# A change to a kernel

A Trainium2 kernel in raw Bass. Each change is traced through the code before it is run; then its result is given, and at the end why.

## The inputs

From the reference program:

~~~python
D_MODEL = 2048
BATCH = 1
SEQ = 256
DEPTH = 2
CHUNK = 64
N_MIXERS = 2
N_A = (DEPTH + N_MIXERS - 1) // N_MIXERS
N_B = DEPTH // N_MIXERS
NORM_EPS = 1e-6
SGU_BLOCK = 128
SGU_WIDTH = 2 * D_MODEL
SGU_GROUPS = 16
SGU_GROUP_DIM = SGU_WIDTH // SGU_GROUPS
MLA_HEADS = 16
Q_LORA_RANK = 448
KV_LORA_RANK = 512
QK_NOPE_DIM = 128
QK_ROPE_DIM = 64
V_HEAD_DIM = 128
MLA_WIDTH = MLA_HEADS * V_HEAD_DIM
ROPE_THETA = 10000.0
Q_BLOCK = 128
N_MIXERS_2 = 3
HEAD_DIM = 64
ROPE_DIM = HEAD_DIM // 4
ROPE_THETA_2 = 500000.0
NORM_EPS_2 = 1e-5
A_HEADS = D_MODEL // HEAD_DIM
A_KV_HEADS = A_HEADS // 8
A_GROUP = A_HEADS // A_KV_HEADS
A_WIDTH = A_HEADS * HEAD_DIM
A_KV_WIDTH = A_KV_HEADS * HEAD_DIM
A_IN = 2 * A_WIDTH + 2 * A_KV_WIDTH
A_WINDOW = 128
A_QBLOCK = 128
B_HEADS = D_MODEL // HEAD_DIM
B_KV_GROUPS = 4
B_GROUP = B_HEADS // B_KV_GROUPS
B_WIDTH = B_HEADS * HEAD_DIM
B_KV_WIDTH = B_KV_GROUPS * HEAD_DIM
B_N_BRANCH = 3
CMP_BLOCK = 32
CMP_STRIDE = 16
SLC_BLOCK = 64
def setup_inputs(seed=0):
    out = dict(first_inputs(seed))
    for name, value in second_inputs(seed + 1).items():
        if name != "x":
            out[name + "_2"] = value
    return out
def setup_inputs(seed=0):
    import zlib
    import numpy as np
    out = dict(_drawn_inputs(seed))
    spreads = {}
    factors = {'ada_b': 2.928,
     'sgu_norm_g': 5.804,
     'sgu_b_s': 4.799,
     'mla_q_norm_g': 8.0,
     'mla_kv_norm_g': 3.65,
     'norm_w_2': 8.0,
     'final_norm_w_2': 7.806,
     'a_sinks_2': 4.903,
     'b_cmp_k_pos_2': 8.0,
     'b_cmp_v_pos_2': 16.032}
    for name, (base, spread) in spreads.items():
        noise = np.random.default_rng([zlib.crc32(name.encode()), seed]).standard_normal(out[name].shape)
        drawn = base * np.exp(spread * noise) if base else spread * noise
        out[name] = __import__('jax').numpy.asarray(drawn.astype(out[name].dtype))
    for name, factor in factors.items():
        out[name] = (out[name] * factor).astype(out[name].dtype)
    return out
~~~

## The kernel

This version passes the check below. Parts that the changes do not touch are left out, as marked.

~~~python
from contextlib import ExitStack
import numpy as np
import concourse.bass as bass
from concourse import mybir
from concourse.alu_op_type import AluOpType as ALU
F32 = mybir.dt.float32
F32R = mybir.dt.float32r
I32 = mybir.dt.int32
ACT = mybir.ActivationFunctionType
AX = mybir.AxisListType.X
ds = bass.ds
P = 128
S = 256
TB = S // P
D = 2048
KT = D // P
NB = 512
CHUNK_KT = 4
SPLIT_KT = 2
RING = 4
CPB = KT // CHUNK_KT
SCPB = KT // SPLIT_KT
# ... lines 23 to 25 left out
SGU_G = 16
SGU_GD = SGU_W // SGU_G
# ... lines 28 to 32 left out
QL_P = QL // 4
HPP = 2
HD = 64
NKV = 4
HG = 8
HW = HG * HD
RD = 8
SCALE2 = float(HD) ** -0.5
NCMP = (S - 32) // 16 + 1
CL, CS, CH = 32, 16, 256
ADA_C = 512
ADA_N = D // ADA_C
NEG = -1e30
SCW = 3 * P
STAGES = 5
CONST_COLS = {"ident": P,  "mask_chunk": SCW, "mask_causal": SCW, "mask_window": SCW,
# ... lines 49 to 55 stand in the diff
        out[name] = (at, n)
        at += n
    return out, at
CONST_AT, CONST_N = offsets(CONST_COLS)
VEC_AT, VEC_N = offsets(VEC_COLS)
def shape_constants():
    q, k = np.arange(P)[:, None], np.arange(P)[None, :]
    f = np.float32
    add = lambda ok: np.where(ok, 0.0, NEG).astype(f)
    zero = np.zeros((P, P), f)
    chunk = add(k // 64 <= q // 64)
    causal = add(k <= q)
    out = {"ident": np.eye(P, dtype=f),
# ... lines 69 to 84 left out
    return np.ascontiguousarray(np.concatenate([out[n] for n in CONST_COLS], 1).astype(f))
def build(nc, T, stages=STAGES):
    es = ExitStack()
    with es:
        def sb(name, cols, dt=F32):
            return es.enter_context(nc.sbuf_tensor(name, [P, cols], dt))
        def sem(name):
            return es.enter_context(nc.semaphore(name))
        def sb_both(name, cols):
            at = -(-nc.sbuf_base // 32) * 32
# ... lines 95 to 99 left out
        reg_w, reg_w_r = sb_both("reg_w", RING * CHUNK_KT * NB)
        reg_raw = sb("reg_raw", RING * SPLIT_KT * NB)
        reg_c = sb("reg_c", 10465)
# ... lines 103 to 105 left out
        ps = es.enter_context(nc.psum_tensor("ps", [P, 8, NB], F32))
# ... lines 107 to 125 left out
        gate_g = sb("gate_g", D)
        def cst(name, lo=0, n=None):
            at, w = CONST_AT[name]
            return cst_sb[:, at + lo:at + lo + (w - lo if n is None else n)]
        def vec(name, lo=0, n=None):
            at, w = VEC_AT[name]
            return vec_sb[:, at + lo:at + lo + (w - lo if n is None else n)]
# ... lines 133 to 137 left out
        ident = cst("ident")
# ... lines 139 to 185 left out
        cols = lambda reg, lo, n: reg[:, lo:lo + n]
        tn = lambda ap: ap.rearrange("p (t n) -> p t n", t=TB)
        raw = [tn(cols(reg_c, m * 1024, 1024)) for m in range(3)]
# ... lines 189 to 191 left out
        o_grp = tn(cols(reg_c, 7168, 1024))
        prob4 = [cols(reg_c, 8192 + m * SCW, SCW) for m in range(4)]
        kT_grp = [cols(reg_c, 9728 + m * S, S) for m in range(2)]
        scr = reg_a[:, TB * D:]
        probT2 = [cols(scr, m * SCW, SCW) for m in range(2)]
        o_tmp = tn(cols(scr, 768, 1024))
        rope2_t = [cols(scr, 1792 + m * 128, 128) for m in range(4)]
        p_cmp = cols(scr, 2304, TB * HG * NCMP)
        pT_cmp = cols(scr, 2544, S).rearrange("p (t n) -> p t n", t=TB)
        v_bd = cols(scr, 2800, HW)
        gates = tn(cols(scr, 3312, TB * 96))
        kcmp_all = cols(scr, 3504, NKV * NCMP)
        kcmp_grp = cols(scr, 3564, NCMP)
# ... lines 205 to 214 stand in the diff
        red = sm(TB * RD)
        turns = sm(TB * RD)
        cos2 = sm(TB * RD)
        sin2 = sm(TB * RD)
        sinks = sm(NKV * HG)
        sink_grp = sm(HG)
# ... lines 221 to 231 left out
        w_full = [sem(f"w_full{s}") for s in range(RING)]
        raw_full = [sem(f"raw_full{s}") for s in range(RING)]
        hi_done = sem("hi_done")
        lo_done = sem("lo_done")
        w_used = sem("w_used")
# ... lines 237 to 240 left out
        proj_free = sem("proj_free")
# ... lines 242 to 300 left out
        w2_in = sem("w2_in")
# ... lines 302 to 335 left out
        cmp_exp = sem("cmp_exp")
        cmp_turned = sem("cmp_turned")
        cmp_copied = sem("cmp_copied")
        vbd_done = sem("vbd_done")
        cmp_pv = sem("cmp_pv")
# ... lines 341 to 346 stand in the diff
        cmp_kv = sem("cmp_kv")
        gates_done = sem("gates_done")
        ysq_done = sem("ysq_done")
        chunk_base, block_base, chunks_per, split_base, whole_base = {}, {}, {}, {}, {}
        c_at = b_at = s_at = 0
        for name, blocks, chunks, split in (
# ... lines 353 to 363 stand in the diff
            assert c_at % RING == 0
        def x_final(idx, b):
            if idx <= 2:
                return x_blk, 4 * (idx - 1) + b + 1
            return proj_free, block_base[("a_out", "b_out")[idx - 3]] + b + 1
        more_after = {"sgu_out": stages >= 2, "mla_out": stages >= 3, "a_out": stages >= 4}
        def block_done(name, b):
            return (b + 1) * chunks_per[name] + chunk_base[name]
        def filled(c_base, c):
            return 16 * (c_base // RING + c // RING + 1)
        def filled_at(c_base, c, j):
            if isinstance(c, int):
                return filled(c_base, c + j)
# ... lines 377 to 381 left out
        def _(sp):
            sp.dma_start(cst_sb[:, :], T["consts"]).then_inc(consts_in, 16)
            sp.dma_start(vec_sb[:, :], T["vecs"]).then_inc(consts_in, 16)
            sp.dma_start(x_sb, T["x"][0].rearrange("(t p) n -> p t n", p=P)).then_inc(x_in, 16)
            def chunk(c, src, rows=P, slot=None, dst=None):
                sp.wait_ge(w_used, c - RING + 1)
                if dst is None:
                    dst = ring[0:rows, slot, :, 0:src.shape[-1]]
                    src = src.rearrange("(k p) n -> p k n", p=rows)
                sp.dma_start(dst, src).then_inc(w_full[slot], 16)
            def raw_chunk(name, c, src, slot, first=False):
                if not first:
                    sp.wait_ge(lo_done, c + (split_base[name] - RING + 1))
                sp.dma_start(raw_ring[:, slot, :, 0:src.shape[-1]], src.rearrange("(k p) n -> p k n", p=P)
                             ).then_inc(raw_full[slot], 16)
            def stream(name, n0, n1, w, col0, cpb=SCPB, width=NB):
                def body(n):
                    for j in range(cpb):
                        raw_chunk(name, cpb * n + j, w[j * 256:(j + 1) * 256, ds(col0 + n * NB, width)], j % RING)
                if n1 - n0 == 1:
                    body(n0)
# ... lines 403 to 412 stand in the diff
            def ada0_tile(t, us, first=False):
                for u in us:
                    for m in range(2):
                        q = 2 * u + m
                        if not first:
                            sp.wait_ge(ada0_used, 4 * t + q - 3)
                        sp.dma_start(ada0_buf[:, q, :], T["ada_w"][0][ds((2 * t + u) * P, P), m * D:(m + 1) * D]
                                     ).then_inc(ada0_full[q], 16)
            ada0_tile(0, range(2), first=True)
            with sp.Fori(1, KT // 2) as t:
                ada0_tile(t, range(2))
            sp.dma_start(pos_i[:, :], T["pos"]).then_inc(pos_in, 16)
            sp.dma_start(sinks, T["a_sinks_2"][0:1, :].to_broadcast([P, NKV * HG])).then_inc(sinks_in, 16)
# ... lines 426 to 428 left out
            def uz_block(n):
                if not (isinstance(n, int) and n == 0):
                    sp.wait_ge(mix_done, n)
                sp.dma_start(w_cur, T["w_s"][:, ds(n * GPB * P, GPB * P)].rearrange("p (g n) -> p g n", g=GPB)
                             ).then_inc(wcur_in, 16)
                for part in range(2):
                    if part:
                        if not (isinstance(n, int) and n == 0):
                            sp.wait_ge(y_done, n)
# ... lines 438 to 446 left out
            if stages >= 2:
                stream("mla_in", 0, 6, T["mla_w_in"][0], 0)
                with sp.Fori(0, 4) as i:
                    for u in range(2):
                        pair = 2 * i + u
                        chunk(chunk_base["mla_heads"] + 2 * pair, T["mla_w_uq"][0][:, ds(pair * HPP * QKD, HPP * QKD)],
                              rows=QL_P, slot=2 * u)
                        chunk(chunk_base["mla_heads"] + 2 * pair + 1,
                              T["mla_w_ukv"][0][:, ds(pair * NB, NB)], slot=2 * u + 1)
                stream("mla_out", 0, 4, T["mla_w_out"][0], 0)
            if stages >= 3:
                w = T["a_w_in_2"][0]
                stream("a_kvz", 0, 5, w, D)
                stream_whole("a_q", w)
                stream("a_out", 0, 4, T["a_w_out_2"][0], 0)
            if stages >= 4:
                w = T["b_w_in_2"][0]
                stream("b_kv", 0, 3, w, D)
                stream("b_kv", 3, 4, w, D, width=96)
                stream("b_z", 0, 4, w, D + 6 * NKV * HD + 96)
                w2 = T["b_cmp_k_w2_2"][0].rearrange("(k p) n -> p k n", p=P)
# ... lines 468 to 479 stand in the diff
            for tb in range(TB):
                if stages == 5:
                    sp.wait_ge(out_ready, tb + 1)
                sp.dma_start(T["out"][0][tb * P:(tb + 1) * P, :], (x_sb if stages < 5 else y_sb)[:, tb, :]
                             ).then_inc(out_in, 16)
            sp.wait_ge(out_in, 16 * TB)
        ADA_STAGES = ((0, 2 * D, 1), (1, 0, 0), (1, D, 1), (1, 2 * D, 0))
        @block.gpsimd
        def _(pool):
            pool.memset(ones[:, :], 1.0).then_inc(ones_set, 1)
            def ada_chunks(stage, t):
                layer, col, _ = ADA_STAGES[stage]
                T_ = t + KT * stage
# ... lines 493 to 499 left out
            def init_acc(half, layer, col):
# ... lines 501 to 504 left out
                pool.dma_start(acc[0:1, :], T["ada_b"][layer:layer + 1, col:col + D]).then_inc(acc_init, 16)
            init_acc(0, 0, 0)
            init_acc(1, 0, D)
            pool.dma_start(gate_g[:, :], T["post_g"][0:1, :].to_broadcast([P, D])).then_inc(postg_in, 16)
# ... lines 509 to 519 left out
            pool.wait_ge(w_used, block_done("sgu_uz", 15))
            pool.dma_start(x_sgu, T["x"][0].rearrange("(t p) n -> p t n", p=P)).then_inc(x_back, 16)
            if stages >= 2:
                pool.wait_ge(proj_free, block_base["sgu_out"] + 4)
                pool.dma_start(gate_g[:, :], T["post_g"][1:2, :].to_broadcast([P, D])).then_inc(postg_in, 16)
            if stages >= 5:
                pool.wait_ge(w_used, block_done("b_q", NKV - 1))
# ... lines 527 to 530 left out
        def _(pe):
            pe.wait_ge(consts_in, 32)
            pe.wait_ge(ones_set, 1)
            def gemm_k(k, lhs, bank, c_base, c, n_k, width=NB, rows=P):
                j = k // CHUNK_KT
                slot = (c_base + c + j) % RING if isinstance(c, int) else j % RING
                if k % CHUNK_KT == 0:
                    pe.wait_ge(w_full[slot], filled_at(c_base, c, j))
# ... lines 539 to 541 left out
                if k % CHUNK_KT == CHUNK_KT - 1:
                    mm.then_inc(w_used, 1)
# ... lines 544 to 546 left out
            def gemm_split(hi, lo, bank, name, c, n_k=KT, width=NB, norm=None):
                for k in range(n_k):
                    j = k // SPLIT_KT
                    if k % SPLIT_KT == 0:
                        pe.wait_ge(lo_done, c + (split_base[name] + j + 1))
# ... lines 552 to 559 left out
                    if k % SPLIT_KT == SPLIT_KT - 1:
                        mm.then_inc(w_used, 1)
# ... lines 562 to 603 left out
            for bank in range(2):
                pe.wait_ge(xT_free[bank], KT // 4)
# ... lines 606 to 647 left out
            if stages >= 2:
# ... lines 649 to 660 left out
                for bank in range(2):
                    pe.wait_ge(xT_free[bank], 2 * KT // 4)
# ... lines 663 to 666 left out
                for k in range(4):
                    for tb in range(TB):
                        at = (k % 2) * S + tb * P
# ... lines 670 to 684 left out
                def gemm_k4(k, lhs, bank, pair, slot, width, rows):
                    if k == 0:
                        pe.wait_ge(w_full[slot], pair_filled(pair))
# ... lines 688 to 690 left out
                    if k == 3:
                        mm.then_inc(w_used, 1)
# ... lines 693 to 695 left out
                def heads(i, par, last=False):
# ... lines 697 to 701 left out
                    for h in range(HPP):
                        for tb in range(TB):
                            at = h * S + tb * P
                            mm = pe.transpose(ps[:, 6, at:at + P], q_sb[par][:, tb, h * QKD:h * QKD + NOPE], ident)
                    mm.then_inc(turned_q, 1)
                    for h in range(HPP):
                        for tb in range(TB):
                            at = h * S + tb * P
# ... lines 710 to 713 left out
                    for h in range(HPP):
                        for tb in range(TB):
                            at = h * S + tb * P
# ... lines 717 to 742 left out
                    for h in range(HPP):
                        v = lambda tb: kv_sb[par][:, tb, h * S + NOPE:(h + 1) * S]
                        at = h * S
# ... lines 746 to 753 left out
                    for h in range(HPP):
                        for tb in range(TB):
                            at = h * S + tb * P
# ... lines 757 to 774 left out
            def kvz(m):
# ... lines 776 to 794 left out
                for br in range(m.branches):
# ... lines 796 to 799 left out
                    for g in range(NKV):
                        for tb in range(TB):
                            at = (g % 2) * S + tb * P
                            mm = pe.transpose(ps[:, 4 + g // 2, at:at + P], k_dup[br][:, tb, g * P:(g + 1) * P], ident)
                    mm.then_inc(m.k_turned, 1)
                if m.branches == 2:
                    for c in range(2):
                        if c:
                            pe.wait_ge(c_copied, 1)
# ... lines 809 to 847 stand in the diff
                is_b = m.branches == 2
                def rows(h):
                    return slice((h % 2) * HD, (h % 2 + 1) * HD)
                def scores(g, u):
                    h, br = u % HG, u // HG
                    pe.wait_ge(m.max_done, NU * g + u + 1)
                    for tb in range(TB):
                        mm = pe.matmul(ps[:, 2 + u % 2, tb * P:tb * P + (tb + 1) * P],
                                       qT_grp[rows(h), h // 2, tb * P:(tb + 1) * P],
                                       kT_grp[br][rows(h), 0:(tb + 1) * P], start=True, stop=True)
# ... lines 858 to 865 left out
                def pv(g, u):
                    h, br = u % HG, u // HG
                    pe.wait_ge(m.ptc_dve if u % 2 else m.ptc_act, (NU // 2) * g + u // 2 + 2)
                    if h == 0:
                        pe.wait_ge(m.o_read, m.reads * (g + 1) + br + is_b)
                    src = raw[br + is_b]
# ... lines 872 to 877 left out
                def group(g, last=False):
                    pe.wait_ge(m.q_roped, g + 1)
                    for bank in range(2):
                        pe.wait_ge((m.ptc_act, m.ptc_dve)[bank], (NU // 2) * g + 1)
# ... lines 882 to 898 left out
                    if is_b:
# ... lines 900 to 902 left out
                        for tb in range(TB):
                            for h in range(HG):
                                at = (tb * HG // 2 + h // 2) * NCMP
# ... lines 906 to 924 left out
                    for u in range(NU):
# ... lines 926 to 928 left out
                        next_queries(1 if is_b and u < 14 else 3 if u < 4 else 2 if u < 6 else 0)
# ... lines 930 to 932 left out
                    for bank in range(2):
                        for j in range(2):
                            for tb in range(TB):
                                pair = 2 * bank + j
                                mm = pe.transpose(ps[:, 4 + bank, j * S + tb * P:j * S + (tb + 1) * P],
                                                  o_grp[:, tb, pair * P:(pair + 1) * P], ident)
                        mm.then_inc(m.ogt_done, 1)
                pe.wait_ge(proj_free, b0)
                for q in range(4):
# ... lines 942 to 947 stand in the diff
                pe.wait_ge(m.ogc_done, NKV + 1)
            for m, idx in ((ma, 2), (mb, 3)):
                if m is not None:
                    norm_start(idx)
# ... lines 952 to 958 stand in the diff
        def _(act):
            act_n = [0]
            def norm_stats(idx):
                if idx == 0:
                    act.wait_ge(x_in, 16)
# ... lines 964 to 980 left out
            def split_chunk(name, c, j):
                g, slot = chunk_base[name], j % RING
                act.wait_ge(raw_full[slot], filled_at(split_base[name], c, j))
                if not (isinstance(c, int) and g + c + j < RING):
                    act.wait_ge(w_used, c + (g + j - RING + 1))
                act.activation(split_ring[:, slot, 0], raw_ring[:, slot], ACT.Copy).then_inc(hi_done, 1)
# ... lines 987 to 989 left out
            def hT_copies(idx, name):
                if idx < 2:
                    act.wait_ge(aff_ready, idx + 1)
                for kp in range(KT // 2):
                    act.wait_ge(xT_done, idx * KT // 2 + kp + 1)
                    for k in (2 * kp, 2 * kp + 1):
                        src = ps[:, 6 + kp % 2, (k % 2) * S:(k % 2 + 1) * S]
# ... lines 997 to 1006 left out
            act.activation(cond, vec("c"), ACT.Silu).then_inc(cond_done, 1)
# ... lines 1008 to 1011 left out
            def v_blocks(i, first=False):
                for u in range(2):
                    splits("sgu_v", 2 * SCPB * i + SCPB * u, start=HT_NEXT if first and not u else LEAD)
                    act.wait_ge(w_used, block_done("sgu_v", 2 * i + u))
# ... lines 1016 to 1027 left out
            def uz(n, first=False):
# ... lines 1029 to 1032 left out
                act.wait_ge(w_used, block_done("sgu_uz", 2 * n))
# ... lines 1034 to 1037 left out
                act.wait_ge(w_used, block_done("sgu_uz", 2 * n + 1))
# ... lines 1039 to 1044 left out
            def square_blocks(name):
                n = chunks_per[name]
                for b in range(4):
                    splits(name, n * b, n, more=b < 3 or more_after[name])
                    act.wait_ge(w_used, block_done(name, b))
# ... lines 1050 to 1059 left out
            if stages >= 2:
                hT_copies(1, "mla_in")
                for b in range(2):
                    splits("mla_in", SCPB * b, start=LEAD if b else HT_NEXT)
                    act.wait_ge(w_used, block_done("mla_in", b))
# ... lines 1065 to 1075 left out
                for b in range(4):
                    if b:
                        splits("mla_in", (b + 2) * SCPB, more=b < 3)
                    act.wait_ge(w_used, block_done("mla_in", b + 2))
# ... lines 1080 to 1087 left out
                def q_copy(p, par):
                    act.wait_ge(w_used, c0 + 2 * p + 1)
                    act.activation(q_sb[par], ps[:, 0:2, 0:HPP * QKD], ACT.Copy).then_inc(proj_free, 1)
                def kv_copy(p, par):
                    act.wait_ge(w_used, c0 + 2 * p + 2)
                    act.activation(kv_sb[par], ps[:, 2:4, :], ACT.Copy).then_inc(proj_free, 1)
                def heads(i, par, last=False):
# ... lines 1095 to 1112 left out
                    act.activation(probT[0], ps[:, 6, 0:SCW], ACT.Copy).then_inc(ptc_act, 1)
# ... lines 1114 to 1116 left out
                    act.activation(oT_mla[0][:, ds(HPP * p, HPP), :], ps[:, 5, :].rearrange("p (h s) -> p h s", h=HPP),
                                   ACT.Copy).then_inc(ogc_up, 1)
# ... lines 1119 to 1137 left out
            def kvz(m):
                if m.branches == 1:
                    splits("a_kvz", 0, start=HT_NEXT)
                    act.wait_ge(w_used, block_done("a_kvz", 0))
                    act.activation(raw[0], ps[:, 0:2, :], ACT.Copy).then_inc(proj_free, 1)
                    z_name, z_at = "a_kvz", 1
                else:
# ... lines 1145 to 1150 stand in the diff
                    act.activation(gates, ps[:, 2:4, 0:96], ACT.Sigmoid).then_inc(proj_free, 1)
                    z_name, z_at = "b_z", 0
                def z_block(b):
                    splits(z_name, SCPB * (b + z_at), more=b < 3)
                    act.wait_ge(w_used, block_done(z_name, b + z_at))
                    bank = 2 * ((b + z_at) % 2)
                    act.activation(z_sb[:, :, b * NB:(b + 1) * NB], ps[:, bank:bank + 2, :], ACT.Silu
                                   ).then_inc(proj_free, 1)
                z_block(0)
                z_block(1)
                for br in range(m.branches):
                    act.wait_ge(m.k_turned, br + 1)
                    act.activation(kT_all[br][:, 0:2, :], ps[:, 4, :].rearrange("p (g s) -> p g s", g=2), ACT.Copy
                                   ).then_inc(m.kT_act, 1)
                if m.branches == 2:
# ... lines 1166 to 1182 stand in the diff
                def q_copy(g):
                    act.wait_ge(w_used, block_done(name, g))
                    act.activation(q_grp, ps[:, 0:2, :], ACT.Copy).then_inc(proj_free, 1)
                def exps(g, u):
                    h, br = u % HG, u // HG
                    act.wait_ge(m.max_done, 2 + NU * g + u + 1)
# ... lines 1189 to 1194 left out
                def group(g, last=False):
# ... lines 1196 to 1204 left out
                    if is_b:
                        act.wait_ge(cmp_turned, g + 1)
                        act.activation(pT_cmp[0:HG * NCMP], ps[0:HG * NCMP, 7, 0:S].rearrange("p (t n) -> p t n", t=TB),
                                       ACT.Copy).then_inc(cmp_copied, 1)
                    for u in range(NU):
                        if u % 2 == 0:
                            act.wait_ge(m.pt_done, 4 + NU * g + u + 1)
                            act.wait_ge(m.pv_done, NU * g + u + 1)
                            act.activation(probT2[0], ps[:, 4, 0:SCW], ACT.Copy).then_inc(m.ptc_act, 1)
# ... lines 1214 to 1251 left out
        def _(dve):
            steps = [0]
            def link(ins):
                steps[0] += 1
                ins.then_inc(dve_step, 1)
                dve.wait_ge(dve_step, steps[0])
# ... lines 1258 to 1264 left out
            def norm_x(idx, eps, final=False):
                dve.wait_ge(ssq_done, idx + 1)
                link(dve.tensor_reduce(rms[:, 0:TB], xsq.rearrange("p (t b) -> p t b", t=TB), AX, ALU.add))
                dve.tensor_scalar(rms[:, 0:TB], rms[:, 0:TB], 1.0 / D, eps, ALU.mult, ALU.add).then_inc(ms_done, 1)
# ... lines 1269 to 1279 left out
            def split_chunk(name, c, j):
                slot = j % RING
                dve.wait_ge(hi_done, c + (split_base[name] + j + 1))
                dve.tensor_tensor(split_ring[:, slot, 1], raw_ring[:, slot], split_ring[:, slot, 0].bitcast(F32),
                                  ALU.subtract).then_inc(lo_done, 1)
            def splits(name, c, n=SCPB, more=True, between=(), start=LEAD):
                between = list(between)
# ... lines 1287 to 1291 left out
            def hT_copies(idx, name):
                for kp in range(KT // 2):
                    dve.wait_ge(hT_up, idx * KT // 2 + kp + 1)
                    pair = slice(2 * kp, 2 * kp + 2)
                    src = lambda k: ps[:, 6 + kp % 2, (k % 2) * S:(k % 2 + 1) * S]
# ... lines 1297 to 1312 left out
            def ada_gemv0(t, us, first=False):
                for u in us:
                    for m in range(2):
# ... lines 1316 to 1320 left out
                        dve.scalar_tensor_tensor(out=acc, in0=ada0_buf[:, q, :], scalar=cond[:, ds(2 * t + u, 1)],
                                                 in1=acc, op0=ALU.mult, op1=ALU.add).then_inc(ada0_used, 1)
            def ada_gemv(stage, t):
                T_, half = t + KT * stage, ADA_STAGES[stage][2]
                def step(j):
                    def run():
# ... lines 1327 to 1329 left out
                        dve.scalar_tensor_tensor(out=acc, in0=ada_buf[:, j, :], scalar=cond[:, ds(t, 1)], in1=acc,
                                                 op0=ALU.mult, op1=ALU.add).then_inc(ada_used, 1)
# ... lines 1332 to 1341 left out
            def affine(layer):
                dve.wait_ge(cols_done, layer + 1)
                link(dve.tensor_copy(aff_b, ps[:, 4, 0:KT]))
                dve.scalar_tensor_tensor(out=aff_a, in0=ps[:, 4, KT:2 * KT], scalar=1.0, in1=vec(f"pre_g{layer}"),
                                         op0=ALU.add, op1=ALU.mult).then_inc(aff_ready, 1)
# ... lines 1347 to 1353 left out
            def v_blocks(i, first=False):
                for u in range(2):
                    t = 4 * i + 2 * u
                    splits("sgu_v", 2 * SCPB * i + SCPB * u, start=HT_NEXT if first and not u else LEAD,
                           between=ada_gemv(0, t) + ada_gemv(0, t + 1))
# ... lines 1359 to 1396 left out
            def uz(n, stage, first=False):
# ... lines 1398 to 1404 left out
                link_at(n, 0, dve.tensor_copy(b_cur, vec("b_s")[:, ds(GPB * n, GPB)]))
# ... lines 1406 to 1416 left out
                for g in range(GPB):
                    cols = slice(g * SGU_GD, (g + 1) * SGU_GD)
# ... lines 1419 to 1437 left out
            def copy_blocks(name, y):
                n = chunks_per[name]
                for b in range(4):
                    splits(name, n * b, n, more=b < 3 or more_after[name],
                           between=[f for t in range(4) for f in ada_gemv(3, 4 * b + t)] if name == "sgu_out" else ())
                    dve.wait_ge(w_used, block_done(name, b))
# ... lines 1444 to 1450 left out
            def post_norm(idx):
# ... lines 1452 to 1454 left out
                dve.tensor_scalar(rms[:, 0:TB], rms[:, 0:TB], 1.0 / D, EPS1, ALU.mult, ALU.add).then_inc(ms_done, 1)
# ... lines 1456 to 1470 left out
            if stages >= 2:
# ... lines 1472 to 1485 left out
                def rope(x1, x2, cos, sin, temps, last_sem):
# ... lines 1487 to 1492 left out
                    dve.tensor_tensor(x2, c, d, ALU.add).then_inc(last_sem, 1)
# ... lines 1494 to 1512 left out
                def rope_q(p, par, k):
# ... lines 1514 to 1528 left out
                    dve.tensor_tensor(x2, c, d, ALU.add).then_inc(q_roped, 1)
                def heads(i, par, last=False):
# ... lines 1531 to 1533 left out
                    for h in range(HPP):
# ... lines 1535 to 1537 left out
                        for tb in range(TB):
                            lo, hi = tb * P, tb * P + (tb + 1) * P
# ... lines 1540 to 1543 left out
                        cols = slice(h * TB, (h + 1) * TB)
                        dve.tensor_scalar(nmx[:, cols], mx[:, cols], -1.0, None, ALU.mult).then_inc(max_done, 1)
# ... lines 1546 to 1587 left out
            def rotation_angles():
# ... lines 1589 to 1610 left out
                dve.tensor_scalar(turns, turns, -1.0, float(np.pi / 2), ALU.mult, ALU.add).then_inc(trig_in, 1)
# ... lines 1612 to 1625 left out
            def kvz(m):
                def keys(br):
                    src = raw[br + (m.branches == 2)]
                    dve.wait_ge(proj_free, block_base["a_kvz" if m.branches == 1 else "b_kv"] + br + m.branches)
# ... lines 1630 to 1639 left out
                else:
                    splits("b_kv", 0, start=HT_NEXT)
                    splits("b_kv", SCPB)
                    keys(0)
                    splits("b_kv", 2 * SCPB)
                    keys(1)
                    splits("b_kv", 3 * SCPB)
                for b in range(2):
                    splits(z_name, SCPB * (b + z_at))
                for br in range(m.branches):
                    dve.wait_ge(m.k_turned, br + 1)
                    dve.tensor_copy(kT_all[br][:, 2:4, :], ps[:, 5, :].rearrange("p (g s) -> p g s", g=2)
# ... lines 1652 to 1680 stand in the diff
                b0 = block_base[name]
                GROUP_STEPS = NU + (2 if not is_b else 13) + 2
                mask = cst("mask_causal" if is_b else "mask_window")
                base, k_at = [0], [0]
                def mark(g):
                    def step(ins):
# ... lines 1687 to 1690 left out
                def softmax(g, u, step):
# ... lines 1692 to 1695 left out
                    for tb in range(TB):
                        n = tb * HG + h
                        lo, hi = tb * P, tb * P + (tb + 1) * P
# ... lines 1699 to 1704 left out
                def finish(g, read, step):
# ... lines 1706 to 1719 left out
                    dst = o_tmp if is_b and read else o_grp
# ... lines 1721 to 1733 left out
                def group(g, last=False):
# ... lines 1735 to 1748 left out
                    if is_b:
# ... lines 1750 to 1752 left out
                        half = HG // 2
# ... lines 1754 to 1762 left out
                        dve.tensor_tensor(pc, pc, cm.rearrange("p (t h n) -> p t h n", t=TB, n=1)
                                          .to_broadcast([P, TB, HG, NCMP]), ALU.subtract).then_inc(cmp_shifted, 1)
# ... lines 1765 to 1785 left out
                    if not is_b:
                        dve.wait_ge(m.max_done, 2 + NU * (g + 1))
                        dve.tensor_tensor(t8(sink_e), t8(nmx2), sink_grp.rearrange("p (t h) -> p t h", t=1)
                                          .to_broadcast([P, TB, HG]), ALU.add).then_inc(m.sink_in, 1)
# ... lines 1790 to 1792 left out
                    for bank in range(2):
                        dve.wait_ge(m.ogc_up, 2 * g + bank + 1)
                        k = ds(4 * g + 2 * bank, 2)
                        v = dve.tensor_tensor(oT_mix[1][:, k, :], ps[:, 4 + bank, :].rearrange("p (j s) -> p j s", j=2),
                                              oT_mix[0][:, k, :].bitcast(F32), ALU.subtract)
                    v.then_inc(m.ogc_done, 1)
                    while k_at[0] < GROUP_STEPS:
                        k_at[0] += 1
                        dve.sem_inc(dve_step, 1)
                for what, n in ((m.max_done, 2), (m.pt_done, 4), (m.pv_done, 2), (m.ptc_dve, 1), (m.scores, 1),
# ... lines 1803 to 1808 stand in the diff
                for j in range(LEAD):
                    split_chunk(f"{m.name}_out", 0, j)
                group(NKV - 1, last=True)
                steps[0] += GROUP_STEPS * NKV
            def residual(m):
                name = f"{m.name}_out"
                for b in range(4):
                    splits(name, SCPB * b, more=b < 3 or more_after.get(name, False))
                    dve.wait_ge(w_used, block_done(name, b))
                    blk = x_sb[:, :, b * NB:(b + 1) * NB]
                    v = dve.tensor_tensor(blk, blk, ps[:, 2 * (b % 2):2 * (b % 2) + 2, :], ALU.add)
                    v.then_inc(proj_free, 1)
            for m, idx in ((ma, 2), (mb, 3)):
                if m is not None:
                    hT_copies(idx, ("a_kvz", "b_kv")[idx - 2])
# ... lines 1824 to 1831 stand in the diff
                        norm_x(idx + 1, EPS2, final=(idx == 3))
INPUTS = ("x", "ada_w", "ada_b", "post_g", "sgu_w_in", "sgu_norm_g", "sgu_w_out", "mla_w_in", "mla_w_uq",
          "mla_w_ukv", "mla_w_out", "final_norm_w_2", "a_w_in_2", "a_sinks_2", "a_w_out_2",
          "b_w_in_2", "b_cmp_k_w1_2", "b_cmp_k_w2_2", "b_cmp_v_w1_2",
          "b_cmp_v_w2_2", "b_w_out_2")
def kernel(**inputs):
    import concourse.bacc as bacc
    from concourse.bass_utils import run_bass_kernel_spmd
    nc = bacc.Bacc("TRN2", target_bir_lowering=False, num_devices=1)
    arrays = {n: np.ascontiguousarray(inputs[n]) for n in INPUTS}
    a = {n: np.asarray(v) for n, v in inputs.items()}
    def columns(v, rows=P):
# ... lines 1844 to 1856 stand in the diff
    arrays["pos"] = np.ascontiguousarray(a["positions_2"].reshape(TB, P).T)
    T = {n: nc.dram_tensor(n, v.shape, mybir.dt.from_np(v.dtype), kind="ExternalInput").ap()
         for n, v in arrays.items()}
    T["out"] = nc.dram_tensor("out", (1, S, D), F32, kind="ExternalOutput").ap()
    build(nc, T)
    r = run_bass_kernel_spmd(nc, [arrays], core_ids=[0])
    return r.results[0]["out"]
~~~

## The check

Each version is built for the chip and then run in the instruction-level simulator with its race detector on. The run must end, and the outputs must be finite and agree with the reference within bounds. A version can fail by a data race, a semaphore race, a deadlock, NaN or inf, wrong values, a read of memory that it has not written, or a refusal by the build. The simulator fills memory that was never written with NaN and refuses most reads of bytes that still belong to an earlier tile. The race detector takes semaphore waits and drains, with what follows from them, as order. Queue order serves between TensorE's matmuls and transposes, except in the row-tile case below; on another engine it does not order a compute instruction's write after an earlier compute instruction's read, whatever the distance. It also counts as data races, when nothing orders them, two engines on one PSUM bank and 32-partition quadrant, reads included; two matmuls from different row tiles of one tiling mode into one bank and quadrant; and two Pool instructions in which different Q7 cores both read or both write the same 16 partitions, the cores being counted from each operand's start partition. A wait on an engine's compute instruction covers its earlier compute instructions. Most reads of SBUF or PSUM bytes last written under another tensor's name are refused, padding included.

## Change 1, to the kernel above

~~~diff
--- before.py
+++ after.py
@@ -49,7 +49,7 @@
               "mask_cmp": TB * NCMP, "mask_sgu": P, "cos": TB * 32, "sin": TB * 32,
               "spread": HG * NCMP, "mask_bd": HW, "inv_freq": RD}
 VEC_COLS = {"c": KT, "pre_g0": KT, "pre_g1": KT, "norm_w0": KT, "norm_w1": KT,
-            "q_g": 4, "kv_g": 4, "b_s": SGU_G, "pos_k": CL, "pos_v": CL}
+            "q_g": 4, "kv_g": 4, "b_s": SGU_G, "pos_k": CL // 2, "pos_v": CL // 2}
 def offsets(cols):
     at, out = 0, {}
     for name, n in cols.items():
@@ -205,10 +205,13 @@
         vcmp = cols(scr, 3580, NKV * HD)
         w2k = cols(scr, 3836, 256).rearrange("p (k n) -> p k n", k=2)
         w2v = cols(scr, 2544, 128).rearrange("p (k n) -> p k n", k=2)
-        hidT = cols(reg_c, 10240, 120).rearrange("p (k n) -> p k n", k=2)
+        hidT = [ap.rearrange("p (k n) -> p k n", k=2)
+                for ap in (cols(reg_c, 10240, 120), sb("hidden_v", 120)[:, :])]
         k_dup = [tn(cols(reg_c, 5120 + m * 1024, 1024)) for m in range(2)]
         kcT = [cols(r_, lo, 1024).rearrange("p (g s) -> p g s", g=NKV) for r_, lo in ((reg_c, 7168), (scr, 768))]
-        unfold = cols(reg_c, 8192, CL * NKV * NCMP).rearrange("p (l g n) -> p l g n", l=CL, g=NKV)
+        unfold = [cols(reg_c, 8192 + m * 960, 960).rearrange("p (k g n) -> p k g n", k=CL // 2, g=NKV) for m in range(2)]
+        kc_dup = tn(gate_g[:, :])
+        w1_ring = reg_raw[:, :].rearrange("p (r k n) -> p r k n", r=RING, k=4)
         pos_i = es.enter_context(nc.sbuf_tensor("pos_i", [P, TB], I32))
         pos_f = sm(TB)
         ang = sm(TB * RD)
@@ -341,6 +344,8 @@
         c_turned = sem("c_turned")
         c_copied = sem("c_copied")
         unfolded = sem("unfolded")
+        w1_full = [sem(f"w1_full{j}") for j in range(RING)]
+        w1_used = sem("w1_used")
         hid_done = sem("hid_done")
         gelu_done = sem("gelu_done")
         cmp_w2 = sem("cmp_w2")
@@ -353,11 +358,11 @@
                 ("sgu_v", 8, SCPB, 1), ("sgu_uz", 16, SCPB, 1), ("sgu_out", 4, 2 * SCPB, 1),
                 ("mla_in", 6, SCPB, 1), ("mla_heads", 16, 1, 0), ("mla_out", 4, SCPB, 1),
                 ("a_kvz", 5, SCPB, 1), ("a_q", 4, CPB, 0), ("a_out", 4, SCPB, 1),
-                ("b_kv", 4, SCPB, 1), ("b_z", 4, SCPB, 1), ("b_cmp", 0, 0, 0), ("b_q", 4, CPB, 0),
+                ("b_kv", 4, SCPB, 1), ("b_z", 4, SCPB, 1), ("b_q", 4, CPB, 0),
                 ("b_out", 4, SCPB, 1)):
             chunk_base[name], block_base[name], chunks_per[name], split_base[name] = c_at, b_at, chunks, s_at
             whole_base[name] = c_at - s_at
-            n_chunks = blocks * chunks if name != "b_cmp" else 2 * CPB
+            n_chunks = blocks * chunks
             c_at += n_chunks
             s_at += n_chunks * split
             b_at += blocks
@@ -403,10 +408,15 @@
                 else:
                     with sp.Fori(n0, n1) as i:
                         body(i)
-            def stream_whole(name, w):
-                with sp.Fori(0, 4) as n:
+            def stream_whole(name, w, between=None):
+                def body(n):
                     for j in range(CPB):
                         chunk(chunk_base[name] + CPB * n + j, w[j * 512:(j + 1) * 512, ds(n * NB, NB)], slot=j)
+                body(0)
+                if between is not None:
+                    between()
+                with sp.Fori(1, 4) as n:
+                    body(n)
             w_in = T["sgu_w_in"][0]
             for j in range(RING):
                 raw_chunk("sgu_v", j, w_in[j * 256:(j + 1) * 256, SGU_W:SGU_W + NB], j, first=True)
@@ -468,12 +478,17 @@
                 for m in range(2):
                     sp.dma_start(w2k[:, :, m * HD:(m + 1) * HD], w2).then_inc(w2_in, 16)
                 sp.dma_start(w2v, T["b_cmp_v_w2_2"][0].rearrange("(k p) n -> p k n", p=P)).then_inc(w2_in, 16)
-                for m, name in enumerate(("b_cmp_k_w1_2", "b_cmp_v_w1_2")):
-                    for j in range(CPB):
-                        chunk(chunk_base["b_cmp"] + m * CPB + j,
-                              T[name][0][j * 512:(j + 1) * 512, :].rearrange("(l d) n -> d l n", d=HD),
-                              slot=j, dst=reg_w[0:HD, j * 2048:(j + 1) * 2048].rearrange("p (l n) -> p l n", n=CH))
-                stream_whole("b_q", w)
+                def w1(m, name):
+                    for j in range(RING):
+                        if m:
+                            sp.wait_ge(w1_used, j + 1)
+                        else:
+                            sp.wait_ge(lo_done, split_base["b_out"] - RING + 1 + j)
+                        sp.dma_start(w1_ring[:, j], T[name][0][j * 512:(j + 1) * 512, :]
+                                     .rearrange("(k p) n -> p k n", p=P)).then_inc(w1_full[j], 16)
+                w1(0, "b_cmp_k_w1_2")
+                stream_whole("b_q", w, between=lambda: w1(1, "b_cmp_v_w1_2"))
+                sp.wait_ge(w1_used, 2 * RING)
                 stream("b_out", 0, 4, T["b_w_out_2"][0], 0)
             if stages < 5:
                 sp.wait_ge(*x_final(stages, 3))
@@ -809,39 +824,38 @@
                         for g in range(NKV):
                             for tb in range(TB):
                                 at = (g % 2) * S + tb * P
-                                lo = c * NKV * HD + g * HD
-                                mm = pe.transpose(ps[0:HD, 6 + g // 2, at:at + P], raw[0][:, tb, lo:lo + HD], ident)
+                                lo = (c * NKV + g) * P
+                                mm = pe.transpose(ps[:, 6 + g // 2, at:at + P], kc_dup[:, tb, lo:lo + P], ident)
                         mm.then_inc(c_turned, 1)
                 z_blocks(1)
-            def compress():
-                for c in range(2):
-                    pe.wait_ge(unfolded, c + 1)
-                    if c:
-                        pe.wait_ge(gelu_done, 1)
-                    for l in range(CL):
-                        j = l // 8
-                        if l % 8 == 0:
-                            pe.wait_ge(w_full[j], filled(whole_base["b_cmp"], c * CPB + j))
+            def compress_w1(c):
+                pe.wait_ge(unfolded, c + 1)
+                if c:
+                    pe.wait_ge(c_copied, 2)
+                for k in range(CL // 2):
+                    j = k // 4
+                    if k % 4 == 0:
+                        pe.wait_ge(w1_full[j], 16 * (c + 1))
+                    for hh in range(2):
+                        mm = pe.matmul(ps[:, 4 + 2 * c + hh, 0:NKV * NCMP], w1_ring[:, j, k % 4, hh * P:(hh + 1) * P],
+                                       unfold[c][:, k, :, :].rearrange("p g n -> p (g n)"),
+                                       start=(k == 0), stop=(k == CL // 2 - 1))
+                    if k % 4 == 3:
+                        mm.then_inc(w1_used, 1)
+            def compress_w2(c):
+                pe.wait_ge(gelu_done, c + 1)
+                pe.wait_ge(w2_in, 48)
+                if c == 0:
+                    for hh in range(2):
+                        mm = pe.matmul(ps[:, 4, 0:NKV * NCMP], w2k[:, hh, :], hidT[c][:, hh, :],
+                                       start=(hh == 0), stop=(hh == 1))
+                else:
+                    for g in range(NKV):
                         for hh in range(2):
-                            mm = pe.matmul(ps[:, 4 + hh, 0:NKV * NCMP],
-                                           reg_w[0:HD, l * CH + hh * P:l * CH + (hh + 1) * P],
-                                           unfold[0:HD, l, :, :].rearrange("p g n -> p (g n)"),
-                                           start=(l == 0), stop=(l == CL - 1))
-                        if l % 8 == 7:
-                            mm.then_inc(w_used, 1)
-                    pe.wait_ge(gelu_done, c + 1)
-                    pe.wait_ge(w2_in, 48)
-                    if c == 0:
-                        for hh in range(2):
-                            mm = pe.matmul(ps[:, 6, 0:NKV * NCMP], w2k[:, hh, :], hidT[:, hh, :],
+                            mm = pe.matmul(ps[0:NCMP, 5, g * HD:(g + 1) * HD],
+                                           hidT[c][:, hh, g * NCMP:(g + 1) * NCMP], w2v[:, hh, :],
                                            start=(hh == 0), stop=(hh == 1))
-                    else:
-                        for g in range(NKV):
-                            for hh in range(2):
-                                mm = pe.matmul(ps[0:NCMP, 7, g * HD:(g + 1) * HD],
-                                               hidT[:, hh, g * NCMP:(g + 1) * NCMP], w2v[:, hh, :],
-                                               start=(hh == 0), stop=(hh == 1))
-                    mm.then_inc(cmp_w2, 1)
+                mm.then_inc(cmp_w2, 1)
             def groups(m):
                 name, NU = m.name + "_q", m.units
                 b0 = block_base[name]
@@ -942,6 +956,11 @@
                     pe.wait_ge(hT_whole, 4 * (1 + is_b) - 3 + q)
                     for k in range(4 * q, 4 * q + 4):
                         gemm_k(k, hT, 0, whole_base[name], 0, KT)
+                    if is_b and q == 1:
+                        compress_w1(1)
+                        compress_w2(0)
+                if is_b:
+                    compress_w2(1)
                 with pe.Fori(0, NKV - 1) as g:
                     group(g)
                 group(NKV - 1, last=True)
@@ -952,7 +971,7 @@
                     pe.wait_ge(proj_free, block_base["a_kvz" if idx == 2 else "b_kv"])
                     kvz(m)
                     if idx == 3:
-                        compress()
+                        compress_w1(0)
                     groups(m)
                     out_blocks(f"{m.name}_out", oT_mix)
         @block.scalar
@@ -1145,6 +1164,12 @@
                     for b in range(3):
                         splits("b_kv", SCPB * b, start=LEAD if b else HT_NEXT)
                         act.wait_ge(w_used, block_done("b_kv", b))
+                        if b == 0:
+                            for e in range(2):
+                                a = act.activation(kc_dup.rearrange("p t (g e n) -> p t g e n", e=2, n=HD)[:, :, :, e, :],
+                                                   ps[:, 0:2, :].rearrange("p t (g n) -> p t g n", n=HD), ACT.Copy)
+                            a.then_inc(proj_free, 1)
+                            continue
                         act.activation(raw[b], ps[:, 2 * (b % 2):2 * (b % 2) + 2, :], ACT.Copy).then_inc(proj_free, 1)
                     splits("b_kv", 3 * SCPB)
                     act.wait_ge(w_used, block_done("b_kv", 3))
@@ -1166,17 +1191,15 @@
                     for c in range(2):
                         act.wait_ge(c_turned, c + 1)
                         for bank in range(2):
-                            a = act.activation(kcT[c][0:HD, 2 * bank:2 * bank + 2, :],
-                                               ps[0:HD, 6 + bank, :].rearrange("p (g s) -> p g s", g=2), ACT.Copy)
+                            a = act.activation(kcT[c][:, 2 * bank:2 * bank + 2, :],
+                                               ps[:, 6 + bank, :].rearrange("p (g s) -> p g s", g=2), ACT.Copy)
                         a.then_inc(c_copied, 1)
                 z_block(2)
                 z_block(3)
             def compress():
                 for c in range(2):
-                    act.wait_ge(w_used, chunk_base["b_cmp"] + (c + 1) * CPB)
-                    if c:
-                        act.wait_ge(cmp_w2, 1)
-                    act.activation(hidT, ps[:, 4:6, 0:NKV * NCMP], ACT.Gelu_apprx_tanh).then_inc(gelu_done, 1)
+                    act.wait_ge(w1_used, (c + 1) * RING)
+                    act.activation(hidT[c], ps[:, 4 + 2 * c:6 + 2 * c, 0:NKV * NCMP], ACT.Gelu_apprx_tanh).then_inc(gelu_done, 1)
             def groups(m):
                 name, NU = m.name + "_q", m.units
                 is_b = m.branches == 2
@@ -1652,29 +1675,29 @@
                                     ).then_inc(m.kT_dve, 1)
                 for b in range(2, 4):
                     splits(z_name, SCPB * (b + z_at), more=b < 3)
+                    if m.branches == 2:
+                        unfold_blocks(b - 2)
                 dve.wait_ge(w_used, block_done(z_name, 3 + z_at))
                 for q in range(4):
                     k = slice(4 * q, 4 * q + 4)
                     dve.tensor_tensor(hT[:, k, :], hT_hi[:, k, :].bitcast(F32), hT_lo[:, k, :].bitcast(F32), ALU.add
                                       ).then_inc(hT_whole, 1)
-            def compress():
-                for c, pos in enumerate(("pos_k", "pos_v")):
-                    dve.wait_ge(c_copied, c + 1)
-                    if c:
-                        dve.wait_ge(w_used, chunk_base["b_cmp"] + CPB)
-                    for a in range(2):
-                        half = slice(a * CS, (a + 1) * CS)
-                        v = None
-                        for g in range(NKV):
-                            src = kcT[c][0:HD, g, :].rearrange("p (n b) -> p n b", b=CS)[:, a:a + NCMP, :]
-                            v = dve.tensor_tensor(unfold[0:HD, half, g, :], src.rearrange("p n b -> p b n"),
-                                                  vec(pos)[0:HD, half].rearrange("p (b n) -> p b n", n=1)
-                                                  .to_broadcast([HD, CS, NCMP]), ALU.add)
-                    v.then_inc(unfolded, 1)
+            def unfold_blocks(c):
+                pos = vec(("pos_k", "pos_v")[c])
+                dve.wait_ge(c_copied, c + 1)
+                for a in range(2):
+                    for e in range(2):
+                        half, k = slice(e * HD, (e + 1) * HD), slice(a * CS // 2, (a + 1) * CS // 2)
+                        src = kcT[c][half].rearrange("p g (n k e) -> p g n k e", k=CS // 2, e=2)[:, :, a:a + NCMP, :, e]
+                        v = dve.tensor_tensor(unfold[c][half, k], src.rearrange("p g n k -> p k g n"),
+                                              pos[half, k].rearrange("p (k g n) -> p k g n", g=1, n=1)
+                                              .to_broadcast([HD, CS // 2, NKV, NCMP]), ALU.add)
+                v.then_inc(unfolded, 1)
+            def compressed():
                 dve.wait_ge(cmp_w2, 1)
-                dve.tensor_copy(kcmp_all, ps[:, 6, 0:NKV * NCMP])
+                dve.tensor_copy(kcmp_all, ps[:, 4, 0:NKV * NCMP])
                 dve.wait_ge(cmp_w2, 2)
-                link(dve.tensor_copy(vcmp[0:NCMP, :], ps[0:NCMP, 7, 0:NKV * HD]))
+                link(dve.tensor_copy(vcmp[0:NCMP, :], ps[0:NCMP, 5, 0:NKV * HD]))
             def groups(m):
                 name, NU = m.name + "_q", m.units
                 is_b = m.branches == 2
@@ -1803,6 +1826,8 @@
                                 (m.ogc_done, 1), (m.o_read, m.reads), (m.og_done, 1)):
                     dve.sem_inc(what, n)
                 rope_q(0, None)
+                if is_b:
+                    compressed()
                 base[0] = steps[0]
                 with dve.Fori(0, NKV - 1) as g:
                     group(g)
@@ -1824,8 +1849,6 @@
                     if idx == 2:
                         rotation_angles()
                     kvz(m)
-                    if idx == 3:
-                        compress()
                     groups(m)
                     residual(m)
                     if stages > idx + 1:
@@ -1844,13 +1867,13 @@
         out = np.zeros((P, v.size // rows), np.float32)
         out[:rows] = v.reshape(-1, rows).T
         return out
-    def rows(v):
-        return np.concatenate([v, np.zeros((P - v.shape[0], v.shape[1]), np.float32)])
+    def positions(v):
+        return v.reshape(CL // 2, 2, HD).transpose(1, 2, 0).reshape(P, CL // 2)
     vecs = {"c": columns(a["c"][0]), "pre_g0": columns(a["pre_g"][0]), "pre_g1": columns(a["pre_g"][1]),
             "norm_w0": columns(a["norm_w_2"][0]), "norm_w1": columns(a["norm_w_2"][1]),
             "q_g": columns(a["mla_q_norm_g"][0], QL_P), "kv_g": columns(a["mla_kv_norm_g"][0]),
             "b_s": a["sgu_b_s"][0].T,
-            "pos_k": rows(a["b_cmp_k_pos_2"][0].T), "pos_v": rows(a["b_cmp_v_pos_2"][0].T)}
+            "pos_k": positions(a["b_cmp_k_pos_2"][0]), "pos_v": positions(a["b_cmp_v_pos_2"][0])}
     arrays["vecs"] = np.ascontiguousarray(np.concatenate([vecs[n] for n in VEC_COLS], 1))
     arrays["w_s"] = np.ascontiguousarray(a["sgu_w_s"][0].transpose(2, 0, 1).reshape(P, -1))
     arrays["consts"] = shape_constants()
~~~

### Trace

1. Inventory.
- `VEC_COLS`: `pos_k` and `pos_v` go from 32 to 16 columns.
- Buffers: `hidT` becomes two tiles (one new, `hidden_v`). `unfold` becomes two 960-column halves at reg_c 8192 and 9152. `kc_dup` views `gate_g`, and `w1_ring` views `reg_raw`.
- Semaphores: `w1_full[4]` and `w1_used` are new.
- Tables: `b_cmp` goes.
- SP: `stream_whole` takes `between`; w1 goes to the raw ring.
- PE: full-height c transposes to banks 6 and 7; `compress_w1` and `compress_w2`; new places inside `groups`.
- ACT: `kc_dup` copies, 128-row `kcT`, and gelu on `w1_used`.
- DVE: `unfold_blocks` inside the z loop; `compressed()` after `rope_q(0, None)`.
- Host: `positions`.

2. Does the packed contraction keep the values? Row r of w1 is l*64+d. Ring slot j tile k%4 gives rows 128k+p, so p = e*64+d with l = 2k+e. `positions` reshapes to (16,2,64) and transposes to (e,d,k), the same layout. `unfold_blocks` splits S=256 as n=16, k=8, e=2. For a=1 it takes n 1..15 and writes k 8..15, which is position 16n+2k'+e. For a=0 it takes n 0..14. Both halves of `kcT` must hold the same d: `kc_dup` has each 64-column head twice in 128 columns, and `lo = (c * NKV + g) * P` runs 0..896, inside 1024. The values agree.

3. Operand legality. `unfold` out, src and pos each have three free dims and all start at partition 0 or 64 together, so there is no quadrant mismatch. The w1 matmuls have K=128, M=128, N=60, one bank each. `w2v` output stays in one bank at partitions 0..14. The four g groups use disjoint columns and each closes before the next opens.

4. Raw ring handover. `w1_ring` slot j is 4*256 = 1024 columns, exactly `SPLIT_KT*NB`. `w1(0)` waits `lo_done` for `split_base["b_out"] - 3 + j`, the count that frees slot j. `lo_done` comes from DVE, which waited `hi_done`, so both readers are covered. `w1(1)` waits `w1_used` j+1 (1..4). `sp.wait_ge(w1_used, 2 * RING)` precedes b_out. `w1_full` reaches 16 and then 32 per slot, and the second DMA is issued only after PE consumed the first, so no mixed count is met.

5. Counts. Removing `b_cmp` takes 8 from `c_at`, and its 8 `w_used` increments go too. 8 is a multiple of RING, so slots keep phase and `filled` loses 2 rounds both in need and in supply. `proj_free` still rises once for block 0 of b_kv, through `a.then_inc` after the loop.

6. Deadlock question. DVE enters `unfold_blocks(0)` after the z block 2 splits. ACT gives both `c_copied` before `z_block(2)`, and PE turns c before `z_blocks(1)`; c=1 waits only `c_copied` 1. Then PE does `compress_w1(0)`, and SP fills `w1(0)`, then `body(0)` of b_q, then `w1(1)`. PE at q=1 wants `w1_full` 32, whose SP waits are `w1_used` 1..4, already given. ACT gelu(1) waits `w1_used` 8, given before PE waits on `gelu_done` 2. `q_copy(0)` comes after that. No cycle.

7. Banks during compression. `compress_w1(0)` writes 4 and 5. The ACT read of bank 4 precedes `c_copied`, and the DVE read of bank 5 precedes `unfolded`. `compress_w1(1)` writes 6 and 7 after `c_copied` 2. `compress_w2(0)` writes bank 4 after gelu(0) has read 4:6. `compress_w2(1)` writes bank 5 after gelu_done 2. Gelu(1) reads 6:8 while PE waits or writes elsewhere. These are ordered.

8. SBUF reuse. `unfold[1]` covers 9152..10112, under prob4[2], prob4[3] and kT_grp. ACT passes `w1_used` 8 before its groups. DVE after `rope_q` passes `cmp_w2` 2. `rope2_t` starts at scr 1792, where kcT[1] ends. `hidT[1]` has its own tensor and is written by gelu before use. `gate_g` is last seen as layer 1's post gain, far upstream of the ACT write. The growth is 480 bytes less 128, small.

9. Moved reads: `compressed()` reads bank 4 on `cmp_w2` 1 and bank 5 on `cmp_w2` 2, now after `rope_q(0, None)`. Which wait keeps PE off these banks until both copies end? PE `group(0)` waits `m.q_roped` 1. That increment belongs to `rope_q(0)`, which is ahead of the copies, so it no longer covers them; before the change the copies stood ahead of `groups`. Next come `ptc_act` and `ptc_dve` at (NU/2)*0+1 = 1. `ptc_dve` 1 is supplied by the `dve.sem_inc` list, also before `rope_q`. Neither covers the copies.

10. What does PE write then? Lines 882 to 898 are left out. The wait pair is indexed by `bank`, and `ptc_act` marks the read of `ps[:, 4, 0:SCW]`, so the pair frees banks 4 and 5 for the query transposes that fill `qT_grp`. Later bank 4/5 writes (probability transposes) need softmax from DVE's group and are safe. The query transposes need only `q_roped`. At that instant DVE starts `tensor_copy(kcmp_all, ps[:, 4, ...])` and then the bank 5 copy. PE's own `compress_w2` order does not cover DVE's reads. The Trainium skill's PSUM page says two engines on one bank and quadrant collide whatever the address, and nothing printed separates these.

11. Weighing. Values, rings, counts and SBUF aliases close. The one open place is DVE's reads of banks 4 and 5 in `compressed()` against PE's first transposes of group 0, both released by `q_roped` 1. The write itself lies in omitted lines, but the printed waits point at those banks. A data race on PSUM is the forecast; possible wrong `kcmp_all` values would follow from it.

Verdict before the run: it fails with a data race (chance of passing: 27 in 100).

### Result

The version failed with a data race.

~~~text
PsumBankConflict: PSUM bank conflict (core 0): PE WRITE(ps) and the earlier DVE READ(ps) both use PSUM bank 4, partitions 0-31, and nothing orders them: the earlier instruction is DVE instruction #1569 and engine PE is only synchronized with DVE instructions through #1568.
Prior Instruction I-12358 : DVE TensorCopy wait:S[cmp_w2]>=1 out=[dt.float32@reg_a_set+7600:[[8192, 128], [1, 60]]] in=[dt.float32@ps_set+2048:[[4096, 128], [1, 60]]] 
Current Instruction I-6460 :  PE Matmult wait:S[b_ogc_done]>=R[PE_tmp_6451] out=[dt.float32@ps_set+2048:[[4096, 128], [1, 128]]] in=[dt.float32@cst_sb_set:[[2206, 128], [1, 128]], dt.float32@reg_c_set+5120:[[10465, 128], [1, 128]]] start_tensor_calc=True stop_tensor_calc=True is_transpose=True tile_size=(128, 128) tile_position=(0, 0) 
Prior Instruction Traceback:
  File 
~~~

## Trying a fix

Steps 9 and 10 found this fault. DVE instruction #1569 is the `kcmp_all` copy out of bank 4; PE knows DVE only through #1568, which fits `q_roped` 1 from `rope_q(0, None)`. The repair must put both copies of `compressed()` ahead of that increment.

~~~diff
--- before.py
+++ after.py
@@ -1826,7 +1826,7 @@
                                 (m.ogc_done, 1), (m.o_read, m.reads), (m.og_done, 1)):
                     dve.sem_inc(what, n)
-                rope_q(0, None)
                 if is_b:
                     compressed()
+                rope_q(0, None)
                 base[0] = steps[0]
                 with dve.Fori(0, NKV - 1) as g:
~~~

`group(0)` on PE waits `q_roped` 1 first, and that increment now follows both copies, so banks 4 and 5 are covered. No new cycle is visible: both `compress_w2` calls precede `group(0)` and need nothing from `rope_q`. `base[0]` is still taken after both calls, so the `link` count is unchanged. The remaining risk is a second fault in the unfolding, the SBUF reuse or left-out lines that the first message hid. A pass is likely. Chance of passing: 85 in 100.

The patched version passed the check.

The run confirms that with both copies ahead of `rope_q(0, None)` no race is reported; the patched version was not run on a chip. The patch cures the fault, and gives up rotating the first queries while `compress_w2(1)` may still run. "The repair must put both copies" ahead of that increment is too strong: a count raised by the second copy, waited for by PE before `group(0)`, would serve as well.

## Why change 1 failed

The rule, two engines on one bank and quadrant, stands in the message and the Trainium skill's PSUM page. Before the change `compress()` read its banks ahead of `groups(m)`, so PE's `pe.wait_ge(m.q_roped, g + 1)` covered both reads: a wait on an engine's compute instruction covers its earlier compute instructions. By that page a chip is harmed when the accesses overlap: `PSUM_COLLISION` and wrong data.

The trace in hindsight. Step 9 decided it, and step 10 placed the write.

Step 10 is false in "The query transposes need only `q_roped`": the message shows the transpose waiting on `b_ogc_done` too, and step 9 itself lists the `ptc` waits. The `ogc_done` count is given in advance by the same `sem_inc` list, so the conclusion holds.

Step 10 rested on left-out lines for what PE writes after these waits; the message settles that for bank 4, columns 0 to 127. For bank 5 it stays likely. The body of this `rope_q` is left out as well, so that its last instructions raise `q_roped` is inferred, in the trace and in the fix; the message's #1568, just ahead of the first copy, and the pass with the two calls exchanged both fit it.

The patched version, in which only the order of two DVE calls differs, supports the closing of rings, counts, `kcT` layout and SBUF reuse in the simulator.

To carry over. When a PSUM read is moved behind the increment that releases another engine, and to a bank which that engine writes next, list every wait ahead of that write and check that at least one is met only after the read.
